# A change to a kernel

A Trainium2 kernel in raw Bass. Each change is traced through the code before it is run; then its result is given, and at the end why.

## The inputs

From the reference program:

~~~python
D_MODEL = 1024
BATCH = 1
SEQ = 1024
DEPTH = 1
DEC_BATCH = 1
DEC_SEQ = 64
PAST_LEN = 256
CHUNK = 64
MIX_WIDTH = D_MODEL
RWKV_WIDTH = MIX_WIDTH // 2
RWKV_HEAD = 64
RWKV_HEADS = RWKV_WIDTH // RWKV_HEAD
DECAY_LORA = 32
AAA_LORA = 32
GATE_LORA = 64
GLA_WIDTH = MIX_WIDTH - RWKV_WIDTH
GLA_HEADS = 4
GLA_DV = GLA_WIDTH // GLA_HEADS
GLA_DK = GLA_DV // 2
GLA_KEY_WIDTH = GLA_HEADS * GLA_DK
GLA_GATE_RANK = 16
GLA_TAU = 16.0
RWKV_PROJ = 3 * RWKV_WIDTH + DECAY_LORA + AAA_LORA + GATE_LORA
GLA_PROJ = 2 * GLA_KEY_WIDTH + GLA_WIDTH + GLA_GATE_RANK + GLA_WIDTH
IN_PROJ = RWKV_PROJ + GLA_PROJ
N_GROUPS = 4
EXPERTS_PER_GROUP = 4
N_EXPERTS = N_GROUPS * EXPERTS_PER_GROUP
TOP_K = 2
D_EXPERT = 512
RMS_EPS = 1e-6
LNX_EPS = 64e-5
kernel_name = "rwkv7_gla_hier_moe_streaming_step"
~~~

The reference program's inputs, by name, type and shape:

~~~text
x_prompt: float32 [1, 1024, 1024]
x_sample: float32 [1, 64, 1024]
c_prompt: float32 [1, 1024]
c_sample: float32 [1, 1024]
state_rwkv_shift: float32 [1, 1, 1664]
state_rwkv_wkv: float32 [1, 1, 8, 64, 64]
state_gla_kv: float32 [1, 1, 4, 64, 128]
w_ada: float32 [1, 1024, 6144]
b_ada: float32 [1, 6144]
norm1_g: float32 [1, 1024]
norm2_g: float32 [1, 1024]
w_in: float32 [1, 1024, 3216]
mu_shift: float32 [1, 1664]
w0: float32 [1, 512]
w_decay_up: float32 [1, 32, 512]
a0: float32 [1, 512]
w_a_up: float32 [1, 32, 512]
w_g_up: float32 [1, 64, 512]
k_k: float32 [1, 512]
k_a: float32 [1, 512]
r_k: float32 [1, 8, 64]
lnx_w: float32 [1, 512]
lnx_b: float32 [1, 512]
w_gla_gate_up: float32 [1, 16, 256]
b_gla_gate: float32 [1, 256]
gla_norm_g: float32 [1, 512]
w_out: float32 [1, 1024, 1024]
w_router_group: float32 [1, 1024, 4]
b_router_group: float32 [1, 4]
w_router_expert: float32 [1, 1024, 16]
b_router_expert: float32 [1, 16]
w_expert_gate: float32 [1, 16, 1024, 512]
w_expert_up: float32 [1, 16, 1024, 512]
w_expert_down: float32 [1, 16, 512, 1024]
w_ada_final: float32 [1024, 2048]
b_ada_final: float32 [2048]
normf_g: float32 [1024]
~~~

## The kernel

This version passes the check below. Parts that the changes do not touch are left out, as marked.

~~~python
from contextlib import ExitStack
import concourse.bass as bass
from concourse import mybir
F32 = mybir.dt.float32
I32 = mybir.dt.int32
U32 = mybir.dt.uint32
ALU = mybir.AluOpType
ACT = mybir.ActivationFunctionType
AX_X = mybir.AxisListType.X
P = 128
D = 1024
KT = D // P
SEQ = 1024
DEC = 64
T = SEQ + DEC
NP = SEQ // P
NT = NP + 1
# ... lines 18 to 32 left out
for _name, _n in (("mu", 13), ("w0", 4), ("a0", 4), ("kk", 4), ("ka", 4), ("rk", 4), ("lw", 4), ("lb", 4),
# ... lines 34 to 53 left out
        banks = ctx.enter_context(nc.psum_tensor("banks", [P, 8 * 512], F32))
        psum = [banks[:, 512 * i:512 * i + 512] for i in range(8)]
        c = {
            "ident": sb("ident", [P, P]), "ones": sb("ones", [P, P]), "headones": sb("headones", [P, P]),
            "after": sb("after", [P, P]),
# ... lines 59 to 93 left out
def modulation_block(nc, a, d, c, psum):
    with nc.cleanup_on_exit(), ExitStack() as ctx:
# ... lines 96 to 159 left out
        def _(sp):
# ... lines 161 to 170 left out
            for name, src in (("mu", a["mu_shift"]), ("w0", a["w0"]), ("a0", a["a0"]), ("kk", a["k_k"]),
# ... lines 172 to 194 left out
        def _(pool):
# ... lines 196 to 205 left out
            nc.gpsimd.affine_select(out=c["ident"][:, :], in_=c["ones"][:, :], pattern=[[1, P]], compare_op=ALU.is_equal,
                                    fill=0.0, base=0, channel_multiplier=-1).then_inc(ident_made, 1)
            nc.gpsimd.affine_select(out=c["after"][:, :], in_=c["ones"][:, :], pattern=[[1, P]], compare_op=ALU.is_gt,
                                    fill=0.0, base=0, channel_multiplier=-1).then_inc(ident_made, 1)
            nc.gpsimd.affine_select(out=c["upto"][:, :], in_=c["ones"][:, :], pattern=[[1, P]], compare_op=ALU.is_ge,
                                    fill=0.0, base=0, channel_multiplier=-1).then_inc(ident_made, 1)
# ... lines 212 to 297 left out
        def _(dve):
# ... lines 299 to 313 left out
            for half in range(2):
                q = slice(64 * half, 64 * half + 64)
# ... lines 316 to 320 left out
            for half in range(2):
                q = slice(64 * half, 64 * half + 64)
# ... lines 323 to 345 left out
def projection_block(nc, a, d, c, banks):
    with nc.cleanup_on_exit(), ExitStack() as ctx:
# ... lines 348 to 378 left out
        def of_bank(first, i, rows=P):
            three = banks[0:rows, 512 * first:512 * first + 1536].rearrange("p (c t) -> p c t", c=3)
# ... lines 381 to 459 left out
        def out_of(first, i, rows=P):
            lo, hi = CHUNKS[i]
            return banks[0:rows, 512 * (first + i):512 * (first + i) + hi - lo]
# ... lines 463 to 532 left out
        def _(act):
# ... lines 534 to 543 left out
            def take(n, src, done, index):
                need(act, sg(n + "_mixed"), done * 2)
                unpack(n, src, sg(n + "_read"))
                nc.scalar.copy(raw[n][:, SEQ + 1:SEQ + 2], sh[:, index]).then_inc(sg(n + "_before"), 1)
# ... lines 548 to 554 left out
            def features(j):
# ... lines 556 to 570 left out
                take("k", B, j, bass.ds(4 + j, 1))
# ... lines 572 to 585 left out
                take("r", A, j, bass.ds(j, 1))
# ... lines 587 to 591 left out
                take("v", A, j, bass.ds(8 + j, 1))
# ... lines 593 to 637 left out
        def _(dve):
# ... lines 639 to 645 left out
            def token_mix(n, dst, mu, done, index, step):
# ... lines 647 to 652 left out
                nc.vector.scalar_tensor_tensor(dst[:, X1], df[:, X1], mu, r[:, 1:SEQ + 1], ALU.mult, ALU.add).then_inc(sg(done), 1)
                nc.vector.scalar_tensor_tensor(dst[:, X2], df[:, X2], mu, r[:, SEQ + 2:], ALU.mult, ALU.add).then_inc(sg(done), 1)
# ... lines 655 to 669 left out
            token_mix("v", kk, par[:, PC["mu"] + 12:PC["mu"] + 13], "lora_mixed", slice(12, 13), 0)
            dve.wait_ge(sg("lora_made"), 3)
            def features(j):
# ... lines 673 to 685 left out
                token_mix("k", mix["k"], col("mu", j + 4), "k_mixed", bass.ds(4 + j, 1), 3 * j + 1)
# ... lines 687 to 692 left out
                token_mix("r", mix["r"], col("mu", j), "r_mixed", bass.ds(j, 1), 3 * j + 2)
# ... lines 694 to 721 left out
                token_mix("v", mix["v"], col("mu", j + 8), "v_mixed", bass.ds(8 + j, 1), 3 * j + 3)
# ... lines 723 to 770 left out
def recurrence_block(nc, a, o, d, c, psum):
    with nc.cleanup_on_exit(), ExitStack() as ctx:
# ... lines 773 to 781 left out
        MT, RBT, RKT = [sb(n, [P, 2, 512]) for n in ("MT", "RBT", "RKT")]
# ... lines 783 to 787 left out
        ATT, tB, tK, tV, tGV, Gn, SA = [sb(n, [P, 512]) for n in ("ATT", "tB", "tK", "tV", "tGV", "Gn", "SA")]
        tKI = sb("tKI", [P, 256])
        S, Ss = sb("S", [P, NJ, 64]), sb("Ss", [P, NJ, P])
# ... lines 791 to 807 left out
        def w(eng, name, value):
            need(eng, sg(name), value)
# ... lines 810 to 835 left out
        def _(sp):
            def store(n, m):
                w(sp, "x1_made", 2 * (n + 1))
# ... lines 839 to 841 left out
            def load_feats(n, u, m):
                before = reg(sp, n - 1)
                for name in ("O_done", "Y_done", "yg_made", "yr_made"):
# ... lines 845 to 848 left out
            def load_x(n, m):
                w(sp, "x1_made", 2 * n)
# ... lines 851 to 859 left out
                sp.dma_start(rbias[:, 0:NG], a["b_router_group"].to_broadcast([P, NG])).then_inc(sg("router_loaded"), 16)
                sp.dma_start(rbias[:, NG:], a["b_router_expert"].to_broadcast([P, NE])).then_inc(sg("router_loaded"), 16)
                sp.dma_start(state_in[0:64, :].rearrange("v (h k) -> v h k", h=8), a["state_rwkv_wkv"].rearrange("l b h v k -> v (l b h) k")).then_inc(sg("state_loaded"), 16)
                gla_in = a["state_gla_kv"].rearrange("l b (p q) k v -> q k (l b p) v", q=2)
                for q in range(2):
                    sp.dma_start(gin[64 * q:64 * q + 64, :, :], gla_in[q]).then_inc(sg("state_loaded"), 16)
            load_feats(0, 0, P)
            load_x(0, P)
            constants()
            load_feats(1, 1, P)
            with sp.Fori(1, 4) as k:
                for u in range(2):
                    load_feats(2 * k + u, u, P)
                    load_x(2 * k + u - 1, P)
                    store(2 * k + u - 2, P)
            load_feats(8, 0, DEC)
            load_x(7, P)
            store(6, P)
            load_x(8, DEC)
            store(7, P)
            store(8, DEC)
            for i, (wkv_out, gla_out) in enumerate(((o[3], o[4]), (o[6], o[7]))):
                sp.wait_ge(sg("wkv_turned"), i + 1)
                sp.dma_start(wkv_out.rearrange("l b h v k -> v (l b h) k"), wkv[0:64, i, :].rearrange("v (h k) -> v h k", h=8)).then_inc(sg("states_out"), 16)
                sp.wait_ge(sg("G_kept"), i + 1)
                g_out = gla_out.rearrange("l b (p q) k v -> q k (l b p) v", q=2)
                for q in range(2):
                    sp.dma_start(g_out[q], gkeep[64 * q:64 * q + 64, i, :, :]).then_inc(sg("states_out"), 16)
            sp.wait_ge(sg("states_out"), 96)
            sp.wait_ge(sg("x1_stored"), 145)
            sp.wait_ge(sg("h2_stored"), 145)
        @block.tensor
        def _(pe):
            def turn(bank, src, m, n1, name):
                for j in range(src.shape[1]):
                    mm = pe.transpose(bank[0:m, j * P:(j + 1) * P], src[:, j, 0:m], ident[:, :])
                mm.then_inc(sg(name), 1)
            def scores(banks_, lhs, rhs, m, name):
                for i in range(4):
                    for g in range(2):
                        j, q = head(2 * i + g)
                        mm = pe.matmul(banks_[g][0:m, i * P:i * P + m], lhs[q, j, 0:m], rhs[q, j, 0:m], start=True, stop=True)
                        if i == 3:
                            mm.then_inc(sg(f"{name}{g}_done"), 1)
            FIRST, SECOND = slice(0, 64), slice(64, P)
            def ready(*waits):
                waits = [(sg(name), reg(pe, value)) for name, value in waits]
                pe.wait_ge(sg("eps_made"), 2)
                for s_, value in waits:
                    need(pe, s_, value)
            def by_halves(bank, lhs, rhs, m, done):
                for i in range(4):
                    for q in halves(m):
                        mm = pe.matmul(bank[q, 64 * i:64 * i + 64], lhs[q, i, :], rhs[q, i, :], start=True, stop=True)
                mm.then_inc(done, 1)
            def back(n0, nm, m):
                def mu():
                    w(pe, "Y_read", n0)
                    pe.matmul(psum[7][:, :], headones[:, :], Ys[:, :, :].rearrange("p a b -> p (a b)"), start=True, stop=True).then_inc(sg("mu_done"), 1)
# ... lines 919 to 936 stand in the diff
                        for q in range(4 * part, 4 * part + 4):
                            mm = pe.matmul(psum[6 + half][0:m, :], yT[:, q, 0:m], w_out[:, q, 512 * half:512 * half + 512],
                                           start=q == 0, stop=q == KT - 1)
                        if part == 1:
                            mm.then_inc(sg(f"wo{half}_done"), 1)
# ... lines 942 to 950 stand in the diff
                        for q in range(4):
                            mm = pe.transpose(b_[:, q * P:q * P + m], h2[0:m, (4 * half + q) * P:(4 * half + q + 1) * P], ident[0:m, 0:m])
                        mm.then_inc(sg(f"ht{half}_done"), 1)
                    return run
                def rt():
                    w(pe, "ht0_read", n0)
                    w(pe, "ht1_read", n0)
                    pe.wait_ge(sg("router_loaded"), 64)
                    for q in range(KT):
                        mm = pe.matmul(psum[7][0:m, 0:NG + NE], h2T[:, q, 0:m], wr[:, q, :], start=q == 0, stop=q == KT - 1)
                    mm.then_inc(sg("rt_done"), 1)
                return {"mu": mu, "gvar": gvar, "var": var, "wo0a": wo(0, 0), "wo0b": wo(0, 1), "wo1a": wo(1, 0), "wo1b": wo(1, 1), "ht0": ht(0), "ht1": ht(1), "rt": rt}
            def first_level(n, u, m, n1):
                F = feats[u]
                def start():
                    w(pe, f"feats{u}_loaded", 24 * (n + 2 - u))
                    w(pe, "TI1_made", 6 * n)
                    w(pe, "TTx1_made", 3 * n)
                    scores(psum[4:6], F[:, F_B:F_B + NJ, :], F[:, F_A:F_A + NJ, :], m, "LT")
                def swap():
                    for g in range(2):
                        w(pe, f"M0{g}_made", n1)
                        pe.matmul(psum[4 + g][0:m, 0:128], c["swap"][0:m, 0:m], M0[0:m, g, :, 1::2], start=True, stop=True).then_inc(sg(f"M0{g}_turned"), 1)
                return start, swap
            def product(n, k, g, m):
                ready((f"TI{g}_made", 6 * n + k), (f"LTm{g}_made", 5 * n + k), (f"XX{g}_made", 6 * n + k - 1))
                by_halves(psum[g], LTm[:, k % 3, g, :, :], TI[:, g, :, :], m, sg(f"X{g}_done"))
            def front(n, u, m, n0, n1, n2, m_next):
                F = feats[u]
                fA, fB, fK, fR, fV = [F[:, f:f + NJ, :] for f in (F_A, F_B, F_K, F_R, F_V)]
                fQD, fKI, fGV = F[:, F_QD:F_QD + 2, :], F[:, F_KI:F_KI + 2, :], F[:, F_GV:F_GV + 4, :]
                back.n1 = n1
                back.xx = 6 * n + (6 if m == P else 5)
                bk = back(n0, None, P) if not (isinstance(n, int) and n == 0) else {}
                start, swap = first_level(n + 1, 1 - u, m_next, n2) if m_next else (None, None)
                def filler(name):
                    if name in bk:
                        bk[name]()
                    elif name == "TB":
                        w(pe, "SA_read", n0)
                        turn(psum[6], fB, m, n1, "TB_done")
                    elif name == "TV":
                        w(pe, "TB_read", n1)
                        turn(psum[6], fV, m, n1, "TV_done")
                    elif name == "TK":
# ... lines 996 to 1031 stand in the diff
                            filler(name)
                for k in range(1, 6):
                    if k > 1:
                        for g in range(2):
                            product(n, k, g, m)
                    fillers(k, 0)
                    for g in range(2):
                        if k == 1:
                            ready(*((("S_made", n0), ("O_read", n0)) if g == 0 else ()))
                        ready((f"XX{g}_made", 6 * n + k), (f"TT{g}_made", 6 * n + k))
                        if k < 5 or m == P:
                            by_halves(psum[2 + 2 * g], TT[:, g, :, :], XX[:, k, g, :, :], m if k < 5 else 64, sg(f"Y{g}_done"))
                        by_halves(psum[3 + 2 * g], XX[:, k, g, :, :], TT[:, g, :, :], m, sg(f"YT{g}_done"))
                    fillers(k, 1)
                if m == P:
                    for g in range(2):
                        ready((f"TI{g}_made", 6 * n + 6), (f"XX{g}_made", 6 * n + 5))
                        for i in range(4):
                            mm = pe.matmul(psum[g][SECOND, 64 * i:64 * i + 64], LTo[:, g, i, :], TI[FIRST, g, i, :], start=True, stop=True)
                        mm.then_inc(sg(f"X{g}_done"), 1)
                    for g in range(2):
                        ready((f"XX{g}_made", 6 * n + 6), (f"TT{g}_made", 6 * n + 6))
                        for i in range(4):
                            mm = pe.matmul(psum[3 + 2 * g][FIRST, 64 * i:64 * i + 64], XX[SECOND, 0, g, i, :], TT[SECOND, g, i, :], start=True, stop=True)
                        mm.then_inc(sg(f"YT{g}_done"), 1)
                w(pe, "TGV_read", n1)
                w(pe, "TKI_read", n1)
                w(pe, "TI0_made", 6 * n + (6 if m == P else 5))
                for hh in range(4):
                    j, q = head(hh)
                    mm = pe.matmul(psum[2][q, j * P:(j + 1) * P], tKI[0:m, hh * 64:hh * 64 + 64], tGV[0:m, hh * P:(hh + 1) * P], start=True, stop=True)
                mm.then_inc(sg("U_done"), 1)
                w(pe, "Ss_made", 2 * n + 2)
# ... lines 1065 to 1070 stand in the diff
                    if h % 2 == 0:
                        pe.matmul(psum[6][0:m, P * j:P * j + P], fA[:, j, 0:m], Ss[:, j, :], start=True, stop=False)
                    mm = pe.matmul(psum[6][0:m, 64 * h:64 * h + 64], MT[0:m, g, i * P:i * P + m], tV[0:m, 64 * h:64 * h + 64], start=False, stop=g == 1)
                mm.then_inc(sg("G_done"), 1)
                if m_next:
                    start()
                for name in ("ht0", "ht1"):
                    if name in bk:
                        bk[name]()
                def gla_rows(heads):
                    for hh in heads:
                        j, q = head(hh)
                        pe.matmul(psum[3][:, hh * P:hh * P + m], Gs[:, hh, :], fQD[:, j, 0:m], start=True, stop=False)
                        mm = pe.matmul(psum[3][:, hh * P:hh * P + m], tGV[0:m, hh * P:(hh + 1) * P], ATT[0:m, hh * P:hh * P + m], start=False, stop=True)
                    return mm
                w(pe, "ATT0_read", n1)
                w(pe, "ATT1_read", n1)
                w(pe, "Gs_made", 2 * n + 2)
                w(pe, "TTx0_made", 3 * n + (3 if m == P else 1))
                gla_rows((0, 1))
                w(pe, "G_read", n1)
                w(pe, "TTx1_made", 3 * n + (3 if m == P else 1))
                for h in range(8):
                    g, i = h % 2, h // 2
                    mm = pe.matmul(psum[6][0:m, 64 * h:64 * h + 64], TTx[0:m, g, i, 0:m], Gn[0:m, 64 * h:64 * h + 64], start=True, stop=True)
                mm.then_inc(sg("SA_done"), 1)
                if "rt" in bk:
                    bk["rt"]()
                if m_next:
                    swap()
                gla_rows((2, 3)).then_inc(sg("O_done"), 1)
                w(pe, "TB_read", n1)
                w(pe, "TK_read", n1)
                w(pe, "SA_read", n1)
                w(pe, "G_added", 2 * n + 2)
                for h in range(8):
                    j, q = head(h)
                    pe.matmul(psum[2][q, 64 * j:64 * j + 64], tB[0:m, 64 * h:64 * h + 64], SA[0:m, 64 * h:64 * h + 64], start=True, stop=False)
                    mm = pe.matmul(psum[2][q, 64 * j:64 * j + 64], tK[0:m, 64 * h:64 * h + 64], tV[0:m, 64 * h:64 * h + 64], start=False, stop=True)
                mm.then_inc(sg("SU_done"), 1)
                if m_next:
                    w(pe, "ht1_read", n0)
                    for g in range(2):
                        product(n + 1, 1, g, m_next)
                for g in range(2):
                    w(pe, f"RBT{g}_read", n1)
                w(pe, "RKT0_read", n1)
                w(pe, "RKT1_read", n1)
                w(pe, "ATT1_read", n1)
                w(pe, "rt_read", n0)
                for h in range(8):
                    j, q = head(h)
                    g, i = h % 2, h // 2
                    y = psum[7][q, P * j:P * j + m]
                    if h % 2 == 0:
                        pe.matmul(psum[7][:, P * j:P * j + m], Ss[:, j, :], fR[:, j, 0:m], start=True, stop=False)
                    pe.matmul(y, SA[0:m, 64 * h:64 * h + 64], RBT[0:m, g, i * P:i * P + m], start=False, stop=False)
                    mm = pe.matmul(y, tV[0:m, 64 * h:64 * h + 64], RKT[0:m, g, i * P:i * P + m], start=False, stop=True)
                mm.then_inc(sg("Y_done"), 1)
# ... lines 1130 to 1143 left out
            pe.wait_ge(sg("Y_read"), 8)
# ... lines 1145 to 1151 left out
            back.n1 = 9
            bk = back(9, None, DEC)
            for name in ("mu", "gvar", "var", "wo0a", "wo0b", "wo1a", "wo1b", "ht0", "ht1", "rt"):
# ... lines 1155 to 1174 left out
        def _(act):
# ... lines 1176 to 1183 left out
            def back(n0, m):
                def yc():
                    w(act, "mu_read", n0)
                    nc.scalar.activation(flat(yrs), flat(Ys), ACT.Square).then_inc(sg("yc_squared"), 1)
                def gvar():
                    w(act, "gvar_done", n0)
                    rsqrt(flat(ors), psum[7][:, :], 1.0 / P, 1, P, "gvar_read", "gr_made", n0)
                def var():
                    w(act, "var_done", n0)
                    rsqrt(flat(yrs), psum[7][:, :], 1.0 / 64, 0, P, "var_read", "yrs_made", n0)
                def norm():
                    w(act, "x1_made", 2 * n0 if isinstance(n0, int) else back.n2)
                    nc.scalar.activation(h2T[0:m, :, :].rearrange("p a b -> p (a b)"), x1[0:m, :], ACT.Square, accum_out=st[0:m, 0:1]).then_inc(sg("x1_squared"), 1)
                    w(act, "x1_squared", n0)
                    rsqrt(st[0:m, 1:2], st[0:m, 0:1], 1.0 / D, 1, m, "x1_log", "x1_rstd", n0)
                def ht(half):
                    w(act, f"ht{half}_done", n0)
                    nc.scalar.copy(h2T[:, 4 * half:4 * half + 4, 0:m], psum[(7, 1)[half]][:, :].rearrange("p (a b) -> p a b", a=4)[:, :, 0:m]).then_inc(sg(f"ht{half}_read"), 1)
                return yc, gvar, var, norm, ht
            def lt(n, m, n0, n1):
                for g in range(2):
                    w(act, f"LT{g}_done", n1)
                    w(act, f"LTm{g}_made", 5 * n)
                    w(act, f"M0{g}_made", n0)
                    w(act, f"X{g}_done", 6 * n)
                    bank = psum[4 + g][:, :].rearrange("p (a b) -> p a b", a=4)
                    for q in halves(m):
                        nc.scalar.copy(LT[q, g, :, :], bank[q, :, q]).then_inc(sg(f"LT{g}_read"), 1)
                    if m == P:
                        nc.scalar.copy(LTo[:, g, :, :], bank[0:64, :, 64:P]).then_inc(sg(f"LT{g}_read"), 1)
            def xk(n, k, m):
                for g in range(2):
                    w(act, f"X{g}_done", 6 * n + k)
                    w(act, f"YT{g}_done", 6 * n + k - 1)
                    nc.scalar.copy(low(XX[0:m, k, g, :, :], k), low(pairs(psum[g], m), k)).then_inc(sg(f"XX{g}_made"), 1)
            def front(n, u, m, n0, n1, n2, m_next):
                first = isinstance(n, int) and n == 0
                back.n2 = reg(act, 2 * n)
                yc, gvar, var, norm, ht = back(n0, P)
                def take(bank, dst, name, free=None, scale=1.0):
                    if free:
                        w(act, free, n0)
                    w(act, name + "_done", n1)
                    nc.scalar.activation(dst, bank, ACT.Copy, scale=scale).then_inc(sg(name + "_read"), 1)
                def xt():
                    for g in range(2):
                        w(act, f"TT{g}_made", 6 * n + 6)
                        w(act, "SA_done", n0)
                        for q in halves(m):
                            nc.scalar.copy(TTx[q, g, :, q], TT[q, g, :, :]).then_inc(sg(f"TTx{g}_made"), 1)
                def x6():
                    for g in range(2):
                        w(act, f"X{g}_done", 6 * n + 6)
                        w(act, f"YT{g}_done", 6 * n + 5)
                        nc.scalar.copy(XX[64:P, 0, g, :, :], psum[g][64:P, 0:256].rearrange("p (i c) -> p i c", i=4)).then_inc(sg(f"XX{g}_made"), 1)
                def yt6():
                    for g in range(2):
                        w(act, f"YT{g}_done", 6 * n + 6)
                        nc.scalar.activation(TTx[0:64, g, :, 64:P], psum[3 + 2 * g][0:64, 0:256].rearrange("p (i c) -> p i c", i=4), ACT.Copy, scale=-1.0).then_inc(sg(f"TTx{g}_made"), 1)
                take(psum[6][0:m, :], tB[0:m, :], "TB", "SU_done")
# ... lines 1244 to 1261 stand in the diff
                take(psum[6][0:m, :], Gn[0:m, :], "G", None, -1.0)
                if m_next:
                    lt(n + 1, m_next, n1, n2)
                first or ht(0)
                first or ht(1)
                take(psum[6][0:m, :], SA[0:m, :], "SA", "Y_done")
                w(act, "SU_done", n0)
                w(act, "yg_made", n0)
                take(psum[3][:, :].rearrange("p (a b) -> p a b", a=4)[:, :, 0:m], Os[:, :, 0:m], "O")
                if m_next:
                    xk(n + 1, 1, m_next)
                w(act, "O_read", n1)
                nc.scalar.activation(ors[:, :, 0:m], Os[:, :, 0:m], ACT.Square).then_inc(sg("O_squared"), 1)
                w(act, "yr_made", n0)
                take(psum[7][:, :].rearrange("p (a b) -> p a b", a=4)[:, :, 0:m], Ys[:, :, 0:m], "Y")
            def turned(i):
                act.wait_ge(sg("S_turned"), i + 1)
                nc.scalar.copy(wkv[:, i, :], psum[6][0:64, :]).then_inc(sg("wkv_turned"), 1)
            lt(0, P, 0, 1)
            xk(0, 1, P)
            steps(act, front)
            turned(0)
            front(8, 0, DEC, 8, 9, 10, 0)
            turned(1)
            yc, gvar, var, norm, ht = back(9, DEC)
            for stage in (yc, gvar, var, norm):
                stage()
            ht(0)
            ht(1)
        @block.vector
        def _(dve):
            V = nc.vector
            dve.sem_inc(sg("x1_stored"), 1)
            dve.sem_inc(sg("h2_stored"), 1)
            dve.wait_ge(sg("zero_states"), 6)
            def constants():
                dve.wait_ge(sg("rows_loaded"), 112)
                for r in range(2):
                    nc.vector.scalar_tensor_tensor(rows[:, r, SCALE, :], rows[:, r, SCALE, :], 1.0, h2[:, :], ALU.add, ALU.mult).then_inc(sg("rows_made"), 1)
                dve.wait_ge(sg("rows_made"), 2)
                dve.wait_ge(sg("router_loaded"), 64)
            def masked(name, bank, dst, g, mk, m, n0, n1, free):
                w(dve, name + "_done", n1)
                if free:
                    w(dve, free, n0)
                nc.vector.tensor_tensor(four(dst, g, m), four_b(bank, m), mask(mk, m), ALU.mult).then_inc(sg(name + "_read"), 1)
            def back(n, u, m, r, n0):
                F = feats[1 - u]
                def mu():
                    w(dve, "mu_done", n0)
                    nc.vector.scalar_tensor_tensor(Ys[:, :, :], psum[7][:, :].rearrange("p (a b) -> p a b", a=4), -1.0 / 64, Ys[:, :, :], ALU.mult, ALU.add).then_inc(sg("mu_read"), 1)
                def yg():
                    w(dve, "gr_made", n0)
                    nc.vector.tensor_tensor(Os[:, :, :], Os[:, :, :], ors[:, :, :], ALU.mult).then_inc(sg("yg_normed"), 1)
                    w(dve, "yg_normed", n0)
                    nc.vector.tensor_tensor(yT[:, 4:8, :], Os[:, :, :], F[:, F_SG:F_SG + 4, :], ALU.mult).then_inc(sg("yg_made"), 1)
                def yr():
                    w(dve, "yrs_made", n0)
                    nc.vector.tensor_tensor(Ys[:, :, :], Ys[:, :, :], yrs[:, :, :], ALU.mult).then_inc(sg("yr_normed"), 1)
                    w(dve, "yr_normed", n0)
                    nc.vector.tensor_tensor(Ys[:, :, :], Ys[:, :, :], F[:, F_WG:F_WG + 4, :], ALU.mult).then_inc(sg("yr_gated"), 1)
                    w(dve, "yr_gated", n0)
                    nc.vector.tensor_tensor(yT[:, 0:4, :], Ys[:, :, :], F[:, F_BG:F_BG + 4, :], ALU.add).then_inc(sg("yr_made"), 1)
                def add(half):
                    cols = slice(512 * half, 512 * half + 512)
                    w(dve, f"wo{half}_done", n0)
                    w(dve, "x1_stored", 16 * (n - 1) + 1)
                    nc.vector.tensor_tensor(x1[0:m, cols], psum[6 + half][0:m, :], rows[0:m, r, GATE, cols], ALU.mult).then_inc(sg(f"gated{half}"), 1)
                    w(dve, f"gated{half}", n0)
                    w(dve, "x_loaded", 16 * n)
                    nc.vector.tensor_tensor(x1[0:m, cols], x1[0:m, cols], x[0:m, cols], ALU.add).then_inc(sg("x1_made"), 1)
                def norm():
                    w(dve, "x1_rstd", n0)
                    w(dve, "h2_stored", 16 * (n - 1) + 1)
                    nc.vector.scalar_tensor_tensor(h2[0:m, :], x1[0:m, :], st[0:m, 1:2], rows[0:m, r, SCALE, :], ALU.mult, ALU.mult).then_inc(sg("h2_scaled"), 1)
                    w(dve, "h2_scaled", n0)
                    nc.vector.tensor_tensor(h2[0:m, :], h2[0:m, :], rows[0:m, r, SHIFT, :], ALU.add).then_inc(sg("h2_made"), 1)
                def rt():
                    w(dve, "rt_done", n0)
                    nc.vector.tensor_tensor(c["logits"][0:m, bass.ds(n - 1, 1), :].rearrange("p a b -> p (a b)"), psum[7][0:m, 0:NG + NE], rbias[0:m, :], ALU.add).then_inc(sg("rt_read"), 1)
                return mu, yg, yr, add, norm, rt
            def start(n, m, n0, n1):
                for g in range(2):
                    w(dve, f"LT{g}_read", 3 * n + (3 if m == P else 1))
                    w(dve, f"M0{g}_turned", n0)
                    V.tensor_tensor(M0[0:m, g, :, :], LT[0:m, g, :, :], over4(c["level"][0:m, 0, :]), ALU.mult).then_inc(sg(f"M0{g}_made"), 1)
                for g in range(2):
                    w(dve, f"M0{g}_made", n1)
                    w(dve, f"YT{g}_done", 6 * n)
                    w(dve, f"TTx{g}_made", 3 * n)
                    V.tensor_tensor(TT[0:m, g, :, :], M0[0:m, g, :, :], over4(c["ident64"][0:m, :]), ALU.add).then_inc(sg(f"TT{g}_made"), 1)
                    w(dve, f"X{g}_done", 6 * n)
                    V.tensor_copy(TI[0:m, g, :, 1::2], over4(c["ident64"][0:m, 1::2])).then_inc(sg(f"TI{g}_odd"), 1)
            def start_turned(n, m, n1):
                for g in range(2):
                    w(dve, f"M0{g}_turned", n1)
                    w(dve, f"TI{g}_odd", n1)
                    V.tensor_tensor(TI[0:m, g, :, 0::2], psum[4 + g][0:m, 0:128].rearrange("p (i c) -> p i c", i=4),
                                    over4(c["ident64"][0:m, 0::2]), ALU.add).then_inc(sg(f"TI{g}_made"), 1)
            def front(n, u, m, n0, n1, n2, m_next):
                first = isinstance(n, int) and n == 0
                mu, yg, yr, add, norm, rt = back(n, u, P, 0, n0)
                at = bass.ds(n, 1)
                def scaled_states():
                    w(dve, "Y_done", n0)
                    w(dve, "S_made", n0)
                    for v in range(2):
                        q = slice(64 * v, 64 * v + 64)
                        nc.vector.tensor_tensor(Ss[q, :, q], S[q, :, :], c["decay_mid"][q, :, at].to_broadcast([64, NJ, 64]), ALU.mult).then_inc(sg("Ss_made"), 1)
                    w(dve, "O_done", n0)
                    w(dve, "G_made", n0)
                    for v in range(2):
                        q = slice(64 * v, 64 * v + 64)
                        nc.vector.tensor_tensor(Gs[q, v::2, :], G[q, :, :], c["gla_mid"][q, :, at].to_broadcast([64, 2, P]), ALU.mult).then_inc(sg("Gs_made"), 1)
                def update(k):
                    for g in range(2):
                        if k < 5 or m == P:
                            h_ = m if k < 5 else 64
                            w(dve, f"Y{g}_done", 5 * n + k)
                            w(dve, f"TI{g}_made", 6 * n + k)
                            to = low(TI[0:h_, g, :, :], k)
                            V.tensor_tensor(to, to, low(pairs(psum[2 + 2 * g], h_), k), ALU.subtract).then_inc(sg(f"TI{g}_made"), 1)
                        w(dve, f"YT{g}_done", 6 * n + k)
                        w(dve, f"TT{g}_made", 6 * n + k)
                        to = high(TT[0:m, g, :, :], k)
                        V.tensor_tensor(to, to, high(pairs(psum[3 + 2 * g], m), k), ALU.subtract).then_inc(sg(f"TT{g}_made"), 1)
                update(1)
                first or mu()
# ... lines 1390 to 1413 stand in the diff
                    q = slice(64 * v, 64 * v + 64)
                    nc.vector.tensor_tensor(G[q, :, :], Gs[q, v::2, :], psum[2][q, 0:256].rearrange("p (a b) -> p a b", a=2), ALU.add).then_inc(sg("G_added"), 1)
                w(dve, "G_added", 2 * n + 2)
                nc.vector.tensor_tensor(G[:, :, :], G[:, :, :], c["gla_end"][:, :, at].to_broadcast([P, 2, P]), ALU.mult).then_inc(sg("G_made"), 1)
                if m_next:
                    start(n + 1, m_next, n1, n2)
                first or rt()
                if m_next:
                    start_turned(n + 1, m_next, n2)
                w(dve, "SU_done", n1)
                for v in range(2):
                    q = slice(64 * v, 64 * v + 64)
                    nc.vector.tensor_tensor(S[q, :, :], Ss[q, :, q], psum[2][q, 0:256].rearrange("p (a b) -> p a b", a=4), ALU.add).then_inc(sg("S_added"), 1)
                w(dve, "S_added", 2 * n + 2)
                nc.vector.tensor_tensor(S[:, :, :], S[:, :, :], c["decay_end"][:, :, at].to_broadcast([P, NJ, 64]), ALU.mult).then_inc(sg("S_made"), 1)
            def keep(i):
                dve.wait_ge(sg("G_made"), 8 + i)
                nc.vector.tensor_copy(gkeep[:, i, :, :], G[:, :, :]).then_inc(sg("G_kept"), 1)
            start(0, P, 0, 1)
            start_turned(0, P, 1)
            steps(dve, front, constants)
            keep(0)
            dve.wait_ge(sg("state_loaded"), 48)
            dve.wait_ge(sg("S_turned"), 1)
            dve.wait_ge(sg("state_turned"), 1)
            dve.wait_ge(sg("G_kept"), 1)
            nc.vector.tensor_copy(S[:, :, :], psum[7][:, 0:256].rearrange("p (a b) -> p a b", a=4)).then_inc(sg("state_taken"), 1)
            nc.vector.tensor_copy(G[:, :, :], gin[:, :, :]).then_inc(sg("state_taken"), 1)
            dve.wait_ge(sg("state_taken"), 2)
            front(8, 0, DEC, 8, 9, 10, 0)
            keep(1)
            mu, yg, yr, add, norm, rt = back(9, 1, DEC, 1, 9)
            for stage in (mu, yg, yr):
                stage()
            add(0)
            add(1)
            norm()
            rt()
            dve.wait_ge(sg("G_kept"), 2)
            dve.wait_ge(sg("rt_read"), 9)
def experts_block(nc, a, d, c, psum, final_rows):
    with nc.cleanup_on_exit(), ExitStack() as ctx:
        sems = {}
        def sg(name):
            if name not in sems:
                sems[name] = nc.alloc_semaphore(name="moe_" + name)
            return sems[name]
        def sb(name, shape, dt=F32):
            return ctx.enter_context(nc.sbuf_tensor("moe_" + name, shape, dt))
        ident, ones, after, logits = c["ident"], c["ones"], c["after"], c["logits"]
        E4 = [P, NT, 4]
        E16 = [P, NT, NG, EG]
        lg, ex, eq, group = [sb(n, E4) for n in ("lg", "ex", "eq", "group")]
        le, prob, prob2 = [sb(n, E4) for n in ("le", "prob", "prob2")]
        picked = [sb(f"picked{i}", E4) for i in range(2)]
        tmp16 = sb("tmp16", E16)
        chosen = [sb(f"chosen{i}", E16) for i in range(2)]
        either = sb("either", E16)
        gmax, first, pg, emax, v1, v2 = [sb(n, [P, NT]) for n in ("gmax", "first", "pg", "emax", "v1", "v2")]
# ... lines 1473 to 1501 left out
        def w(eng, name, value):
            need(eng, sg(name), value)
# ... lines 1504 to 1559 left out
        def _(pe):
# ... lines 1561 to 1594 left out
            def step(b, u):
                first = isinstance(b, int) and b == 0
# ... lines 1597 to 1599 left out
                first or down_rows(b - 1, 1 - u, now)
# ... lines 1601 to 1638 left out
        def _(dve):
# ... lines 1640 to 1652 left out
            def one_hot_of_max(out, v, top):
                then(V.tensor_tensor(eq[:, :, :], v, wide(top, E4), ALU.is_equal))
                then(V.scalar_tensor_tensor(eq[:, :, :], c4, -4.0, eq[:, :, :], ALU.add, ALU.mult))
                then(reduce(first[:, :], eq[:, :, :], ALU.min))
                then(V.tensor_scalar(first[:, :], first[:, :], 4.0, None, ALU.add))
                then(V.tensor_tensor(out, c4, wide(first[:, :], E4), ALU.is_equal))
# ... lines 1659 to 1699 left out
            then(V.tensor_scalar(first[:, :], count[:, 0:NT], float(P), None, ALU.mult))
            then(V.tensor_tensor(over[:, :, :], total[:, :].unsqueeze(2).to_broadcast([P, NE, NT]),
                                 first[:, :].unsqueeze(1).to_broadcast([P, NE, NT]), ALU.is_gt))
# ... lines 1703 to 1770 left out
        def w(eng, name, value):
            need(eng, sg(name), value)
# ... lines 1773 to 1869 left out
~~~

## The check

Each version is built for the chip and then run in the instruction-level simulator with its race detector on. The run must end, and the outputs must be finite and agree with the reference within bounds. A version can fail by a data race, a semaphore race, a deadlock, NaN or inf, wrong values, a read of memory that it has not written, or a refusal by the build. The simulator fills memory that was never written with NaN and refuses most reads of bytes that still belong to an earlier tile. The race detector takes semaphore waits and drains, with what follows from them, as order. Queue order serves between TensorE's matmuls and transposes, except in the row-tile case below; on another engine it does not order a compute instruction's write after an earlier compute instruction's read, whatever the distance. It also counts as data races, when nothing orders them, two engines on one PSUM bank and 32-partition quadrant, reads included; two matmuls from different row tiles of one tiling mode into one bank and quadrant; and two Pool instructions in which different Q7 cores both read or both write the same 16 partitions, the cores being counted from each operand's start partition. A wait on an engine's compute instruction covers its earlier compute instructions. Most reads of SBUF or PSUM bytes last written under another tensor's name are refused, padding included.

## Change 1, to the kernel above

~~~diff
--- before.py
+++ after.py
@@ -919,18 +919,16 @@
                 def gvar():
                     w(pe, "O_squared", n0)
                     w(pe, "mu_read", n0)
+                    w(pe, "TGV_read", back.n1)
                     pe.matmul(psum[7][:, :], ones[:, :], ors[:, :, :].rearrange("p a b -> p (a b)"), start=True, stop=True).then_inc(sg("gvar_done"), 1)
                 def var():
                     w(pe, "yc_squared", n0)
                     w(pe, "gvar_read", n0)
-                    w(pe, "MT1_read", back.n1)
                     pe.matmul(psum[7][:, :], headones[:, :], yrs[:, :, :].rearrange("p a b -> p (a b)"), start=True, stop=True).then_inc(sg("var_done"), 1)
                 def wo(half, part):
                     def run():
                         if part == 0:
-                            w(pe, ("RBT0_read", "RBT1_read")[half], back.n1)
-                            if half == 1:
-                                w(pe, "var_read", n0)
+                            w(pe, ("ATT0_read", "ATT1_read")[half], back.n1)
                             w(pe, "yr_made", n0)
                             w(pe, "yg_made", n0)
                             pe.wait_ge(sg("w_out_loaded"), 16)
@@ -942,9 +940,7 @@
                     return run
                 def ht(half):
                     def run():
-                        if half == 0:
-                            w(pe, "ATT1_read", back.n1)
-                        else:
+                        if half == 1:
                             w(pe, "XX1_made", back.xx)
                         w(pe, "h2_made", n0)
                         b_ = psum[(7, 1)[half]]
@@ -996,36 +992,35 @@
                         w(pe, "TV_read", n1)
                         turn(psum[6], fK, m, n1, "TK_done")
                     elif name == "MT":
-                        w(pe, "TK_read", n1)
-                        w(pe, "Y_read", n0)
-                        w(pe, "gvar_read", n0)
+                        w(pe, "TKI_read", n1)
+                        w(pe, "TGV_read", n1)
+                        w(pe, "var_read", n0)
                         scores(psum[6:8], fK, fA, m, "MT")
                     elif name == "RBT":
                         w(pe, "MT0_read", n1)
                         w(pe, "MT1_read", n1)
-                        w(pe, "var_read", n0)
                         scores(psum[6:8], fB, fR, m, "RBT")
                     elif name == "RKT":
                         w(pe, "RBT0_read", n1)
                         w(pe, "RBT1_read", n1)
-                        w(pe, "x1_made", 2 * n)
                         scores(psum[6:8], fK, fR, m, "RKT")
                     elif name == "ATT":
                         w(pe, "RKT0_read", n1)
-                        w(pe, "TGV_read", n1)
+                        w(pe, "RKT1_read", n1)
                         for hh in range(4):
                             j, q = head(hh)
                             mm = pe.matmul(psum[6 + hh % 2][0:m, j * P:j * P + m], fKI[q, j, 0:m], fQD[q, j, 0:m], start=True, stop=True)
                             if hh >= 2:
                                 mm.then_inc(sg(f"ATT{hh % 2}_done"), 1)
                     elif name == "TGV":
-                        w(pe, "RKT1_read", n1)
+                        w(pe, "Y_read", n0)
+                        w(pe, "mu_read", n0)
                         turn(psum[7], fGV, m, n1, "TGV_done")
                     elif name == "TKI":
-                        w(pe, "ATT0_read", n1)
+                        w(pe, "TK_read", n1)
                         turn(psum[6], fKI, m, n1, "TKI_done")
-                fill = {(1, 1): ["TB", "mu"], (2, 0): ["TV"], (2, 1): ["gvar", "TK"], (3, 0): ["MT"], (3, 1): ["var"], (4, 0): ["RBT"],
-                        (4, 1): ["wo0a", "wo0b"], (5, 0): ["wo1a"], (5, 1): ["wo1b", "RKT", "TGV", "ATT", "TKI"]}
+                fill = {(1, 1): ["TB", "mu"], (2, 0): ["TV", "TGV"], (2, 1): ["gvar", "TK"], (3, 0): ["TKI", "var"], (3, 1): ["MT"], (4, 0): ["RBT"],
+                        (4, 1): ["RKT"], (5, 0): ["ATT"], (5, 1): ["wo0a", "wo0b", "wo1a", "wo1b"]}
                 def fillers(k, part):
                     for name in fill.get((k, part), ()):
                         if name in bk or name in ("TB", "TV", "TK", "MT", "RBT", "RKT", "TGV", "ATT", "TKI"):
@@ -1065,6 +1060,8 @@
                 w(pe, "MT0_read", n1)
                 w(pe, "MT1_read", n1)
                 w(pe, "TV_read", n1)
+                w(pe, "ATT0_read", n1)
+                w(pe, "gated0", n0)
                 for h in range(8):
                     j, q = head(h)
                     g, i = h % 2, h // 2
@@ -1244,18 +1241,18 @@
                 xk(n, 2, m)
                 take(psum[6][0:m, :], tV[0:m, :], "TV", "Y_done")
                 first or yc()
+                take(psum[7][0:m, :], tGV[0:m, :], "TGV", "O_done")
                 first or gvar()
                 take(psum[6][0:m, :], tK[0:m, :], "TK", "SU_done")
                 xk(n, 3, m)
+                take(psum[6][0:m, 0:256], tKI[0:m, :], "TKI", "U_done")
                 first or var()
                 xk(n, 4, m)
                 xk(n, 5, m)
-                first or norm()
-                take(psum[7][0:m, :], tGV[0:m, :], "TGV", "O_done")
-                take(psum[6][0:m, 0:256], tKI[0:m, :], "TKI", "U_done")
+                xt()
                 if m == P:
                     x6()
-                xt()
+                first or norm()
                 if m == P:
                     yt6()
                 w(act, "SA_done", n0)
@@ -1390,24 +1387,24 @@
                 update(2)
                 scaled_states()
                 first or yg()
+                update(3)
                 masked("MT0", psum[6], MT, 0, "after", m, n0, n1, "G_done")
                 masked("MT1", psum[7], MT, 1, "after", m, n0, n1, "G_done")
-                update(3)
                 masked("RBT0", psum[6], RBT, 0, "upto", m, n0, n1, "Y_done")
                 masked("RBT1", psum[7], RBT, 1, "upto", m, n0, n1, "Y_done")
-                first or yr()
                 update(4)
-                first or add(0)
-                update(5)
-                first or add(1)
                 masked("RKT0", psum[6], RKT, 0, "upto", m, n0, n1, "Y_done")
                 masked("RKT1", psum[7], RKT, 1, "upto", m, n0, n1, "Y_done")
+                first or yr()
                 for g in range(2):
                     w(dve, f"ATT{g}_done", n1)
                     w(dve, "O_done", n0)
                     V.tensor_tensor(ATT[0:m, :].rearrange("p (j g b) -> p g j b", j=2, g=2)[:, g, :, 0:m],
                                     psum[6 + g][0:m, 0:256].rearrange("p (j b) -> p j b", j=2)[:, :, 0:m],
                                     c["upto"][0:m, 0:m].unsqueeze(1).to_broadcast([m, 2, m]), ALU.mult).then_inc(sg(f"ATT{g}_read"), 1)
+                update(5)
+                first or add(0)
+                first or add(1)
                 first or norm()
                 w(dve, "U_done", n1)
                 for v in range(2):
~~~

### Trace

1. Hunks in order.
 - PE `gvar` gains `w(pe, "TGV_read", back.n1)`, and `var` loses `MT1_read` (bank 7).
 - PE `wo` waits on `ATT0_read`/`ATT1_read` instead of the RBT reads, and half 1 loses `var_read` (banks 6, 7).
 - PE `ht(0)` loses `ATT1_read` (bank 7). `ht(1)` is unchanged (bank 1).
 - Fillers MT, ATT, TGV and TKI get new waits, RBT loses `var_read`, RKT loses `x1_made`, and the `fill` table is reordered (banks 6, 7).
 - PE G matmuls gain `ATT0_read` at n1 and `gated0` at n0 (bank 6).
 - ACT: TGV and TKI copies move early, `xt()` moves before `x6()`, and `norm()` moves after `x6()`.
 - DVE: `update(3)` moves before the MT masks, `yr` after RKT, `update(5)` after the ATT masks, and both `add` calls after `update(5)`.

2. PE order in `front(n)` for n>=1, read from `fill`.
 - k=1: Y/YT1, TB, mu.
 - k=2: product, TV, TGV, Y/YT2, gvar, TK.
 - k=3: product, TKI, var, Y/YT3, MT.
 - k=4: product, RBT, Y/YT4, RKT.
 - k=5: product, ATT, Y/YT5, wo0a, wo0b, wo1a, wo1b.
 - Then X6, YT6, U, G, start, ht0, ht1, first gla rows, SA, rt, swap, second gla rows, SU, next product, Y.

3. Bank 6, link by link. TB waits on `SA_read` n0, TV on `TB_read`, TK on `TV_read`, TKI on `TK_read`. MT waits on `TKI_read`, RBT on both MT reads, RKT on both RBT reads, ATT on `RKT0_read`. wo0 waits on `ATT0_read`, G on `gated0` n0, SA on `G_read`. At n=0 there is no wo0 and `gated0` is 0, so G must follow ATT0 directly. The added `w(pe, "ATT0_read", n1)` supplies exactly that, with value 1. At n=5, five `add(0)` calls (fronts 1 to 5) give `gated0` = 5 = n0. At n=8 it is 8. Every writer in the bank follows the previous reader.

4. Bank 7. mu waits on `Y_read` n0, TGV on `mu_read`, and gvar on `TGV_read` n1. var waits on `gvar_read`, and MT on `var_read` and `TGV_read`. RBT and RKT follow by the mask reads; ATT waits on the added `RKT1_read`, and wo1 on `ATT1_read`. Can ht0 overwrite wo1 while DVE reads it? It waits on `h2_made` n0, and DVE issues that after `x1_rstd`, which needs `x1_made` 2n and so both gated reads. rt waits on `ht0_read`, and Y on `rt_read` n0 and `ATT1_read` n1. For n=0, TGV has zero-valued waits and nothing in this block's printed lines has used the bank. No gap appears.

5. The tail, `back(9, None, DEC)`, runs without the fillers between. `back.n1 = 9`; TGV, ATT0 and ATT1 each counted one per front over n=0..8, so 9 is reached. Here wo1a follows var in bank 7 at once, and `var_read` was dropped. Is ACT's read of var's result ordered? wo(1,0) waits on `yr_made` 9. DVE's `yr` waits on `yrs_made` 9, which ACT's `rsqrt` of bank 7 produces after its `var_read` instruction. `w(dve, "yrs_made", n0)` carries the order. For wo0 in bank 6, the last user is the turned state that ACT copies in `turned(1)`; ACT runs that before its `var`, so `yr_made` covers it too. `ht(1)` waits on XX1 at 6*8+5 = 53, and 8 fronts of 6 plus 5 make 53.

6. The state load before front 8 uses bank 7 and DVE's `state_taken` copy. PE lines 1130 to 1151 are partly left out. The first bank 7 user of front 8 is still mu, as before, and the new TGV comes after `mu_read` 8, which DVE issues after `state_taken`. So TGV adds no exposure.

7. Possible cycle, first half. ACT now runs TB, xk2, TV, yc, TGV, gvar, TK, xk3, TKI, var, xk4, xk5, xt, x6, norm, yt6.
 - DVE `mu` needs only mu_done and `update(1)`, so `mu_read` comes; PE issues TGV before Y/YT2, and Y/YT2 needs XX 6n+2 from xk2, already earlier on ACT.
 - PE gvar needs `TGV_read`, which ACT gives once `TGV_done` and `O_done` n0 hold.
 - PE product 3 needs TI 6n+3 from `update(2)`. TKI needs `TK_read`. ACT's xk3 precedes its TKI copy, and PE's product 3 precedes TKI, so the orders agree.
 - DVE `yg` waits on `gr_made` before `update(3)`. PE gvar needs nothing from `update(3)`, so no loop closes.

8. Second half. MT is issued after Y/YT3, and DVE does `update(3)` then MT masks: same order. Product 4 needs TI 6n+4 (`update(3)`), RBT follows, and DVE masks it before `update(4)`. Y/YT4 needs TT 6n+4, also from `update(3)`. RKT follows Y/YT4, and DVE takes `update(4)` then RKT. PE product 5 needs `update(4)`. ATT needs the RKT masks; DVE `yr` lies between and needs only `yrs_made`, from ACT's var. Y/YT5 then feeds `update(5)`. wo needs the ATT reads and `yr_made`, all earlier on DVE. `add(0)` and `add(1)` follow `wo*_done`.

9. Does ACT `xt` before `x6` and `norm` hang? `xt` waits on TT 6n+6: one from `start`, five updates. `update(5)` does not depend on it. `x6` waits on X 6n+6, which PE issues after wo1b once TI is 6n+6, again `update(5)`. `norm` waits on `x1_made` 2n from the adds. YT6 waits on XX 6n+6, and `yt6` follows norm. PE's G waits on `gated0`, not on h2, and PE start waits on TTx1 3n+3, which `yt6` supplies. DVE `norm` gets `x1_rstd` before its `U_done` wait, and PE U does not need h2. It drains. In front 8 (m=64) x6 and yt6 are absent; PE asks TTx 3*8+1 = 25, and xt gives one per g for one half, provided `halves(64)` is one slice, as the unchanged waits assume.

10. SBUF reuse by moved writers.
 - tGV is written after `O_done` n0; PE's earlier U reads are covered. tKI is written after `U_done` n0.
 - TTx by xt is after `SA_done` n0. TT is rewritten only after TTx 3(n+1).
 - Ys: ACT's take of Y waits on `yr_made` n0, so the late `yr` is safe.
 - yT: `yg` waits on gvar's result, and PE issued gvar after the previous wo.
 - h2T scratch in ACT `norm` follows `x1_made`, hence wo1, hence the previous rt.
 - feats: loads wait on `yr_made` and `yg_made`; the next load is needed only at PE start, after wo has waited on `yr_made`.
 - x loads and stores wait on counts of earlier tiles, so the later adds cannot block them in a ring.

11. Row tiles: heads alternate banks with halves in MT, RBT, RKT and ATT, so bank 6 and bank 7 each keep one 64-row tile, if `head` maps parity to half as `scores` implies. TGV, TKI, gvar and wo contract over all 128 rows. Accumulation: wo0a and wo0b are adjacent in bank 6, with no `start=True` between, and wo1 likewise in bank 7. Data are finite and arithmetic is unchanged. No new operand, buffer or semaphore incrementer appears; `gated0` is incremented by DVE alone.

12. Weighing: both bank chains are complete, the three engine orders agree, and removed waits are implied by later ones. The riskiest new access is G overwriting wo0's bank 6, closed by `w(pe, "gated0", n0)`; next is wo1 after var in the tail, closed by `yr_made`. What remains is the left-out Pool code and `need`. The forecast is a pass.

Verdict before the run: it passes the check (chance of passing: 90 in 100).

### Result

The version passed the check. It also gave the right result on a Trainium2 chip.

## Why change 1 passed

A near version failed with a data race:

~~~text
PsumBankConflict: PSUM bank conflict (core 0): DVE READ(banks) and the earlier PE WRITE(banks) both use PSUM bank 7, partitions 0-31, and nothing orders them: the earlier instruction is PE instruction #4549 and engine DVE is only synchronized with PE instructions through #4548.
Prior Instruction I-5082 :  PE Matmult wait:S[TGV_read]>=9 out=[dt.float32@banks_set+3584:[[4096, 128], [1, 512]]] in=[dt.float32@mixer_ors_set:[[512, 128], [1, 512]], dt.float32@ones_set:[[128, 128], [1, 128]]] start_tensor_calc=True stop_tensor_calc=True tile_size=(128, 128) tile_position=(0, 0)  update:S[gvar_done]++1
[cut]
~~~

From that version to this one:

~~~diff
--- before.py
+++ after.py
@@ -919,4 +919,5 @@
                 def gvar():
                     w(pe, "O_squared", n0)
+                    w(pe, "mu_read", n0)
                     w(pe, "TGV_read", back.n1)
                     pe.matmul(psum[7][:, :], ones[:, :], ors[:, :, :].rearrange("p a b -> p (a b)"), start=True, stop=True).then_inc(sg("gvar_done"), 1)
~~~

The easiest place to break was bank 7 in the tail, where `back(9, None, DEC)` runs `mu` and then `gvar` with no filler between them. DVE reads `mu`'s result in the instruction that increments `mu_read`. PE's `gvar` then overwrites the bank.

In the fronts from n=1, the `TGV` filler waits on `mu_read` and runs before `gvar`, so `TGV_read` at `back.n1` carries that order. In the tail `back.n1 = 9`. The nine fronts have already raised `TGV_read` to 9, and no new `TGV` runs. There only `w(pe, "mu_read", n0)` with n0 = 9 orders `gvar` after DVE's read.

The near version lacks that line. Its message shows the PE matmul of `mixer_ors_set` with `wait:S[TGV_read]>=9` and update `gvar_done`, which is a `gvar` with `back.n1` = 9. Front 8 and the tail both have that value, but in front 8 the `TGV` filler supplies the order, so it is the tail's `gvar`. DVE is synchronized only through #4548, the instruction before #4549 and likely `mu`. The DVE read is likely the one in `mu`.

The deciding rule comes from the message and the Trainium skill's PSUM page: two engines on one bank and quadrant, reads included, need an order. The other reuses of banks 6 and 7 traced above are closed by their read waits, by `gated0` for G, by `h2_made` for ht0, and by `yr_made` for the tail's wo0 and wo1.

The trace in hindsight. The forecast was right. Steps 3 to 5 decided it, but the riskiest link was not closed. Step 4 puts gvar on `TGV_read` alone. Step 5 counts that semaphore to 9 for the tail and then examines only wo1, wo0 and `ht(1)`, so `mu` followed by `gvar` is never tested and `mu_read` is not named for `gvar`. Step 12 ranks G and wo1 as the riskiest instead. Recounted: `gated0` = 5 at n=5, `XX1_made` = 53, TTx = 25. Steps 6, 9, 10 and 11 rest partly on left-out lines: the PE state load, `halves`, `load_feats` and `head`. The pass settles those doubts for this input in the simulator, and the chip run gave the right result.

To carry over. When a wait on one PSUM bank is carried through a filler between two stages, check every call that runs the stages without the filler, such as a tail where the filler's semaphore has already reached its value.
